# A change to a kernel

A Trainium2 kernel in raw Bass. Each change is traced through the code before it is run; then its result is given, and at the end why.

## The inputs

From the reference program:

~~~python
D_MODEL = 1024
BATCH = 1
SEQ = 256
DEPTH = 2
N_A_LAYERS = DEPTH // 2
N_B_LAYERS = DEPTH - N_A_LAYERS
CHUNK = 128
A_EXPAND = 2
A_WIDTH = A_EXPAND * D_MODEL
A_GROUPS = 16
A_GROUP_DIM = A_WIDTH // A_GROUPS
HEAD_DIM = 64
N_Q_HEADS = D_MODEL // HEAD_DIM
N_KV_HEADS = max(1, N_Q_HEADS // 8)
Q_PER_KV = N_Q_HEADS // N_KV_HEADS
B_WIDTH = N_Q_HEADS * HEAD_DIM
KV_WIDTH = N_KV_HEADS * HEAD_DIM
WINDOW = 128
ROPE_THETA = 10000.0
EPS = 1e-5
N_MIXERS = 2
N_RET_LAYERS = (DEPTH + 1) // 2
N_MLA_LAYERS = DEPTH // 2
DN_ALPHA = (2.0 * DEPTH) ** 0.25
DN_BETA = (8.0 * DEPTH) ** -0.25
LN_EPS = 1e-5
ROPE_BASE = 10000.0
RET_HEADS = 4
RET_DK = D_MODEL // RET_HEADS
RET_DV = 2 * RET_DK
RET_HK = RET_HEADS * RET_DK
RET_HV = RET_HEADS * RET_DV
RET_IN = 2 * RET_HK + 2 * RET_HV
RET_CHUNK = 128
MLA_HEADS = 8
MLA_NOPE = 128
MLA_ROPE = 64
MLA_VDIM = 128
MLA_Q_RANK = 384
MLA_KV_RANK = 256
MLA_IN = MLA_Q_RANK + MLA_KV_RANK + MLA_ROPE
MLA_QBLOCK = 128
PEER_HEADS = 8
def setup_inputs(seed=0):
    out = dict(first_inputs(seed))
    for name, value in second_inputs(seed + 1).items():
        if name != "x":
            out[name + "_2"] = value
    return out
def setup_inputs(seed=0):
    import zlib
    import numpy as np
    out = dict(_drawn_inputs(seed))
    spreads = {}
    factors = {'a_norm_g': 5.345,
     'a_ln_g': 8.0,
     'a_ln_b': 8.0,
     'a_bs': 8.0,
     'kv_norm_g': 8.0,
     'b_kv': 4.573,
     'b_norm_g': 8.0,
     'b_bq': 8.0,
     'b_sinks': 3.894,
     'ret_gn_g_2': 8.0,
     'ret_gn_b_2': 8.0,
     'mla_q_norm_2': 8.0,
     'mla_kv_norm_2': 8.0,
     'peer_u_2': 2.94}
    for name, (base, spread) in spreads.items():
        noise = np.random.default_rng([zlib.crc32(name.encode()), seed]).standard_normal(out[name].shape)
        drawn = base * np.exp(spread * noise) if base else spread * noise
        out[name] = __import__('jax').numpy.asarray(drawn.astype(out[name].dtype))
    for name, factor in factors.items():
        out[name] = (out[name] * factor).astype(out[name].dtype)
    return out
~~~

## The kernel

This version passes the check below. Parts that the changes do not touch are left out, as marked.

~~~python
from contextlib import ExitStack
import numpy as np
import concourse.bass as bass
from concourse import mybir
P = 128
T = 256
NB = T // P
D = 1024
DC = D // P
W_A = 2048
RING = 2
SPLIT = 4
GATED = 23
SPAN = 39
MERGED = 3
# ... lines 16 to 62 left out
def groups_of(n):
    return range((n - GATED) * GROUPS // SPAN, (n + 1 - GATED) * GROUPS // SPAN)
# ... lines 65 to 70 left out
SLAB0, N_SLABS = first_index(SLAB_STAGES)
X0, _ = first_index(X_STAGES)
SLABS = dict(SLAB_STAGES)
XTILES = dict(X_STAGES)
def gives_tile(name, n):
    if name in ("u0", "u1") or name in ("pq0", "pq1") and n >= MERGED:
# ... lines 77 to 94 left out
def build(nc, h_kept, slabs, x_in, cols_in, rows_in, ws_in, keys_in, pos_row, pos_col, rope_in, diff_in, out):
# ... lines 96 to 99 left out
    with ctx:
        def sb(name, shape, dt=f32):
            return ctx.enter_context(nc.sbuf_tensor(name, shape, dt))
        made = {}
        def sem(name):
            if name not in made:
                made[name] = ctx.enter_context(nc.semaphore(name))
            return made[name]
# ... lines 108 to 114 left out
        w_hi = sb("w_hi", [P, SPLIT, 1024], f32r)
        w_lo = sb("w_lo", [P, SPLIT, 1024], f32r)
        hT_both = sb("hT_both", [P, DC, 2, T], f32r)
        hT_hi, hT_lo = hT_both[:, :, 0, :], hT_both[:, :, 1, :]
# ... lines 119 to 138 left out
        GG = [ctx.enter_context(nc.psum_tensor(f"GG{i}", [P, 2, 512], f32)) for i in range(2)]
        G = [GG[i // 2][:, i % 2, :] for i in range(4)]
# ... lines 141 to 245 left out
        assert GATED * 512 <= 22528 and GATED + SPAN <= 62
        gate16 = picksT[:, 2, :].bitcast(mybir.dt.float16).rearrange("p (a t) -> p a t", a=2)
        picks = picksT[:, :, :].rearrange("p a t -> p (a t)").rearrange("p (b a k) -> p b a k", b=NB, a=3)
        def parts_of(m):
            pair = GG[m % 2]
            return pair[:, :, 0:T], pair[:, :, T:2 * T]
        def pair_taken(l, m):
            return sem(f"pair_taken{l}_{m % 2}"), m // 2
        QUERIES = SLABS["pq0"] - MERGED
        assert all((SLAB0[f"pq{l}"] + MERGED) % 4 == 0 for l in range(2))
# ... lines 256 to 263 left out
        hi_ready = sem("hi_ready")
        split_ready = sem("split_ready")
        half_done = sem("half_done")
# ... lines 267 to 279 left out
        def at(n, size):
            return bass.ds(n * size, size) if not isinstance(n, int) else slice(n * size, (n + 1) * size)
# ... lines 282 to 293 left out
        def g_tile(eng, stage, j, n):
            s = SLAB0[stage] + j
            eng.wait_ge(half_done, n * 2 + 2 * (SLAB0[stage] + 1))
            return G[s % 4], g_free[s % 4]
        def w_tile(eng, stage, g, b):
# ... lines 299 to 301 left out
            else:
                eng.wait_ge(half_done, 2 * (SLAB0[stage] + WIDE[stage] * (g + 1)))
# ... lines 304 to 314 left out
        def _(sp):
            def load(slot, half, slab):
                cols1024 = slice(half * 1024, (half + 1) * 1024)
# ... lines 318 to 333 left out
            for i in range(2 * NB):
                b, half = i // 2, slice(i % 2 * 512, (i % 2 + 1) * 512)
# ... lines 336 to 339 left out
        def _(pe):
# ... lines 341 to 355 left out
            def triple(out, stationary, moving, start, stop):
                (a_hi, a_lo), (b_hi, b_lo) = stationary, moving
                nc.tensor.matmul(out, a_hi, b_hi, start=start, stop=False, skip_group_check=True)
                nc.tensor.matmul(out, a_hi, b_lo, start=False, stop=False, skip_group_check=True)
                return nc.tensor.matmul(out, a_lo, b_hi, start=False, stop=stop, skip_group_check=True)
            def wide_half(stage, g, p, half, src, blocks, parts=range(2)):
                q = 2 * ((SLAB0[stage] + g * WIDE[stage] + p) % 2) + half
                for i in parts:
                    c = 4 * p + 2 * half + i
                    for b in blocks:
                        last = triple(G[wide_slab(stage, g, b) % 4][:, :],
                                      [x[:, c, b * P:(b + 1) * P] for x in src],
                                      [x[:, q, i * 512:(i + 1) * 512] for x in (w_hi, w_lo)],
                                      c == 0, c == 4 * WIDE[stage] - 1)
                return last
            def project_wide(stage, src, ready=None, first=0, needed=lambda p, half: 2 * p + half + 1, following=None):
# ... lines 372 to 376 left out
                for g in range(first, groups):
# ... lines 378 to 380 left out
                    for p in range(per - 2 if tail else per):
                        for half in range(2):
                            inputs_ready(g, p, half)
                            wide_half(stage, g, p, half, src, range(NB)).then_inc(half_done, 1)
                    if tail:
# ... lines 386 to 390 left out
                        for p, half in ((per - 2, 0), (per - 2, 1), (per - 1, 0)):
                            wide_half(stage, g, p, half, src, [1]).then_inc(half_done, 1)
                        wide_half(stage, g, per - 1, 1, src, [1], [0])
                        following()
                        wide_half(stage, g, per - 1, 1, src, [1], [1]).then_inc(half_done, 1)
            def lead_part(s, out, b, chunks, src, rounded, rest, first, final, between=None, transposed=None, by_kind=False):
                hi, lo = [x[:, :, b * P:(b + 1) * P] for x in src]
                def rounded_parts(half):
                    pe.wait_ge(hi_ready, 2 * s + half + 1)
                    for n, (c, part) in enumerate(chunks[half]):
                        if c % 4 == 0:
                            pe.wait_ge(sem(rounded), 2 * b + c // 4 + 1)
                        nc.tensor.matmul(out, hi[:, c, :], w_hi[:, 2 * (s % 2) + half, part],
                                         start=first and half == 0 and n == 0, stop=False, skip_group_check=True)
                def rest_of_weights(half, stop=False):
                    q = half_ready(s, 0, half)
                    for c, part in chunks[half]:
                        nc.tensor.matmul(out, hi[:, c, :], w_lo[:, q, part], start=False,
                                         stop=stop and (c, part) == chunks[half][-1], skip_group_check=True)
                def rest_of_activations(half):
                    for c, part in chunks[half]:
                        if c % 4 == 0:
                            rest(2 * b + c // 4)
                        last = nc.tensor.matmul(out, lo[:, c, :], w_hi[:, 2 * (s % 2) + half, part], start=False,
                                                stop=final and c == DC - 1 and transposed is None, skip_group_check=True)
                    if b == 1:
                        last.then_inc(half_done, 1)
                if transposed is not None:
                    for half in range(2):
                        rounded_parts(half)
                    rest_of_weights(0)
# ... lines 422 to 424 left out
                    rest_of_weights(1, final)
                    transposed(1)
                elif b == 0:
                    for half in range(2):
                        rounded_parts(half)
                    rest_of_weights(0)
                    if between is None:
                        rest_of_weights(1)
                    for half in range(2):
                        rest_of_activations(half)
                    if between is not None:
                        between()
                        rest_of_weights(1)
                elif by_kind:
                    for half in range(2):
                        rounded_parts(half)
                    for half in range(2):
                        rest_of_weights(half)
                    for half in range(2):
                        rest_of_activations(half)
                else:
                    for half in range(2):
                        rounded_parts(half)
                        rest_of_weights(half)
                        rest_of_activations(half)
            def lead_wide(stage, src, transpose_second, rounded, rest, by_slab=False):
                for p, b in ((0, 0), (0, 1), (1, 0), (1, 1)) if by_slab else ((0, 0), (1, 0), (0, 1), (1, 1)):
                    if p == 0:
                        bank_free(wide_slab(stage, 0, b), 0)
                    chunks = [[(4 * p + 2 * half + i, slice(i * 512, (i + 1) * 512)) for i in range(2)] for half in range(2)]
# ... lines 455 to 459 left out
            def project_slab(s, r, src, k, rows, between=None):
# ... lines 461 to 463 left out
                for half in range(2):
                    if half and between is not None:
                        between()
                    q = half_ready(s, r, half)
                    kh = (k + 1) // 2
                    for i in range(kh if half == 0 else k - kh):
                        c = half * kh + i
                        for a in range(2):
                            act = [x[:, c, a * P:(a + 1) * P] if rows else x[:, c, :] for x in src]
                            w = [x[:, q, i * 256:(i + 1) * 256] if rows else x[:, q, i * 256 + a * P:i * 256 + (a + 1) * P]
                                 for x in (w_hi, w_lo)]
                            last = triple(bank[:, a * T:(a + 1) * T], act if rows else w, w if rows else act,
                                          c == 0 and a == 0, c == k - 1)
                    last.then_inc(half_done, 1)
            def lead_rows(stage, src, transpose_second, rounded, rest):
                for b in range(NB):
                    for s in (SLAB0[stage], SLAB0[stage] + 1):
                        if b == 0:
                            bank_free(s, 0)
                        chunks = [[(4 * half + i, slice(i * T, (i + 1) * T)) for i in range(4)] for half in range(2)]
                        lead_part(s, G[s % 4][:, b * T:(b + 1) * T], b, chunks, src, rounded, rest, b == 0, True,
                                  transposed=transpose_second if b == 0 and s > SLAB0[stage] else None)
            def project_merged(l, m):
                s0, pair = SLAB0[f"pq{l}"] + MERGED, m % 2
                s = s0 + m
                if m < 2:
                    for i in range(2):
# ... lines 491 to 506 stand in the diff
                    project_slab(s0 + j, r, src, k, rows)
            def project_rows(stage, src, k):
                project(stage, src, k, True)
            def project_cols(stage, src, k):
                project(stage, src, k, False)
            def x_begin(stage, i):
                x = X0[stage] + i
                if x >= 4:
                    pe.wait_ge(x_free[x % 4], x // 4)
                return X[x % 4]
            def transpose_rows(stage, src, chunks=DC, tiles=None):
                for i in range(XTILES[stage]) if tiles is None else tiles:
                    tile = x_begin(stage, i)
                    for a in range(min(2, chunks - 2 * i)):
                        for b in range(NB):
                            c = 2 * i + a
                            last = nc.tensor.transpose(tile[:, a * T + b * P:a * T + (b + 1) * P],
                                                       src[:, b, c * P:(c + 1) * P], ident[:, :])
                    last.then_inc(x_full, 1)
            def transpose_block(stage, src, ready, b, halves=(0, 1)):
                for i in halves:
                    pe.wait_ge(sem(ready), 2 * b + i + 1)
                    tile = x_begin(stage, 2 * b + i)
                    for c in range(4):
                        o = (4 * i + c) * P
                        last = nc.tensor.transpose(tile[:, c * P:(c + 1) * P], src[:, b, o:o + P], ident[:, :])
# ... lines 533 to 542 left out
            def release_used():
                for stage, i in used:
                    pe.wait_ge(x_full, X0[stage] + i + 1)
                    pe.sem_inc(half_done, 1)
# ... lines 547 to 616 left out
            def gate_chunk(n):
# ... lines 618 to 622 left out
                for a in range(2):
                    last = triple(G[s % 4][:, a * T:(a + 1) * T],
                                  [x[:, q, (c % 4) * 256 + a * P:(c % 4) * 256 + (a + 1) * P] for x in (w_hi, w_lo)],
                                  [x[:, c, :] for x in hT], c == 0 and a == 0, c == DC - 1)
                if c % 4 == 3:
                    last.then_inc(half_done, 1)
# ... lines 629 to 645 left out
            def b_scores(k, tile):
                if k < 4:
                    x_read(pe, "b_qtr", k)
                heads, queries, keys = ((range(4 * k, 4 * k + 4), slice(0, P), P) if k < 4 else
                                        (range(2 * k - 8, 2 * k - 6), slice(P, T), T))
                nc.tensor.matmul(tile[:, :].rearrange("p (a k) -> p a k", k=keys), ident_r[:, :],
                                 bc(B_mask_r[:, T - keys:], 1, len(heads)), start=True, stop=False, skip_group_check=True)
                for a, hd in enumerate(heads):
                    last = nc.tensor.matmul(tile[:, a * keys:(a + 1) * keys], B_qT[:, hd // 2, queries],
                                            kT[hd % 2][:, hd // 8, 0:keys], start=False, stop=True, skip_group_check=True)
# ... lines 656 to 662 left out
            def b_values(k, tile):
# ... lines 664 to 666 left out
                for a in range(4):
                    parts = [(2 * (4 * i + a) + e, kc) for e in range(2) for kc in range(b + 1)]
                    for n, (hd, kc) in enumerate(parts):
                        probs = B_pT0[:, hd, :] if b == 0 else B_pT1[:, hd, kc, :]
                        last = nc.tensor.matmul(tile[:, a * P:(a + 1) * P], v_of(kc, hd), probs,
                                                start=(n == 0), stop=(n == len(parts) - 1))
# ... lines 673 to 709 left out
            def experts(l):
                lead_rows(f"pq{l}", hT, lambda i: transpose_block(f"p_tr{l}", h, f"h_mix{l}", 1, [i]), f"rounded_p_tr{l}",
                          lambda i: x_read(pe, f"p_tr{l}", i))
                def scores(i):
                    b, part = SCORES[i]
                    if part == 1:
                        s = SLAB0[f"pq{l}"] + 2
                        pe.wait_ge(g_free[s % 4], tiles_before(s) + 1)
                    if part:
                        pe.wait_ge(sem(f"summed{l}"), 2 * part + 1 - MERGED + 1)
# ... lines 720 to 725 left out
                project_slab(SLAB0[f"pq{l}"] + 2, 0, hT, DC, False)
# ... lines 727 to 745 left out
                for n in range(GATED - 1):
                    project_merged(l, QUERIES + n)
# ... lines 748 to 756 left out
                def gates(x):
# ... lines 758 to 761 left out
                    for q in range(4):
                        to = X[gate_bank(l, x % 2)][:, q * P:(q + 1) * P]
                        nc.tensor.matmul(to, hot[:, 3 + x % 2, q, :], hot[:, x % 3, q, :], start=True, stop=False,
                                         skip_group_check=True)
                        last = nc.tensor.matmul(to, hot[:, 5 + x % 2, q, :], hot[:, x % 3, q, :], start=False, stop=True,
                                                skip_group_check=True)
                    last.then_inc(x_full, 1)
                w0 = X0[f"p_w{l}"]
                for n in range(GATED - 1, 64):
                    project_merged(l, QUERIES + n)
                    for x in groups_of(n) if GATED <= n < GATED + SPAN else []:
# ... lines 773 to 776 left out
                def v_tile(j, a, i, start, stop):
                    b, d = i // 2, i % 2
                    act = [x[:, (2 * j + a) % 4, b * P:(b + 1) * P] for x in hT]
                    w = [x[:, 2 * ((s0 + j) % 2) + a, d * 512:(d + 1) * 512] for x in (w_hi, w_lo)]
                    return triple(X[(y0 + i) % 4][:, :], act, w, start, stop)
                def v_slab(j, r, first):
                    for a in range(2):
# ... lines 784 to 787 left out
                        last.then_inc(half_done, 1)
# ... lines 789 to 802 left out
                for d in range(2):
                    for j, a in ((2, 0), (2, 1), (3, 0), (3, 1)):
# ... lines 805 to 807 left out
                        elif d:
                            last.then_inc(half_done, 1)
                pe.wait_ge(x_full, y0 + 4)
                pe.sem_inc(half_done, 1)
# ... lines 812 to 827 left out
            def keys_values(n, tile):
                q = 2 * (SLAB0[f"m_kv{n // 4}"] % 2) + n // 2 % 2
                for a in range(2):
                    part = tile[:, a * T:(a + 1) * T]
                    for c in range(2):
                        w0 = (2 * (n % 2) + c) * T
                        first, final = (a, c) == (0, 0), c == 1
                        if n % 2 == 0:
                            last = triple(part, [x[:, q, w0 + a * P:w0 + (a + 1) * P] for x in (w_hi, w_lo)],
                                          [x[:, c, :] for x in cT], first, final)
                        else:
                            last = triple(part, [x[:, c, a * P:(a + 1) * P] for x in cT],
                                          [x[:, q, w0:w0 + T] for x in (w_hi, w_lo)], first, final)
# ... lines 841 to 863 left out
            for j in range(SLABS["m_q"]):
                for half in range(2):
# ... lines 866 to 873 left out
                    for c in range(3):
                        for a in range(2):
                            o = tile[:, a * T:(a + 1) * T]
                            if j == 0:
                                last = triple(o, [x[:, 2 + c, a * P:(a + 1) * P] for x in cT],
                                              [x[:, q, c * T:(c + 1) * T] for x in (w_hi, w_lo)],
                                              c == 0 and a == 0, c == 2)
                            else:
                                last = triple(o, [x[:, q, c * T + a * P:c * T + (a + 1) * P] for x in (w_hi, w_lo)],
# ... lines 883 to 913 left out
            def out_half(p, half, parts=(0, 1)):
                if 0 in parts:
                    half_ready(SLAB0["m_out"] + p, 0, half)
                    x_read(pe, f"m_v{2 * p + half}")
                if (p, half, parts[0]) == (0, 0, 0):
                    for b in range(NB):
                        bank_free(wide_slab("m_out", 0, b), 0)
                last = wide_half("m_out", 0, p, half, (M_oTh, M_oTl), range(NB), parts)
                if 1 in parts:
                    last.then_inc(half_done, 1)
# ... lines 924 to 932 left out
        def _(act):
# ... lines 934 to 947 left out
            def split_half(s, half, r=0):
                j = s % 2
                act.wait_ge(slab_loaded[j][half], r * 32 + 16 * (s // 2 + 1))
                n = 2 * s + half - SPLIT
                if n >= 0:
                    act.wait_ge(half_done, r * 8 + (n + 1))
                n = columns_of(s)
                nc.scalar.activation(w_hi[:, 2 * j + half, 0:n], ring[j][:, half * 1024:half * 1024 + n],
                                     ACT.Copy).then_inc(hi_ready, 1)
            def split(s, r=0):
                for half in range(2):
                    split_half(s, half, r)
# ... lines 960 to 972 left out
            def only_split(stage, first=0, count=None):
                for _ in slabs_of(stage, first, count):
                    pass
# ... lines 976 to 997 left out
            def seam(stage, name, following, first=None):
# ... lines 999 to 1005 left out
                if following:
                    split_half(s0, 0)
                root_block(name, 0)
                if following:
                    split_half(s0, 1)
                    split_half(s0 + 1, 0)
                if first is not None:
                    first()
                if following:
                    split_half(s0 + 1, 1)
# ... lines 1016 to 1084 left out
            split_half(0, 0)
            act.wait_ge(sem("cols_loaded"), 16)
            round_tile("a_tr", hT_hi, 0, "a_g")
            split_half(0, 1)
            root_block("a", 1)
            round_tile("a_tr", hT_hi, 1, "a_g")
            split_half(1, 0)
            round_tile("a_tr", hT_hi, 2, "a_g")
            round_tile("a_tr", hT_hi, 3, "a_g")
            split_half(1, 1)
# ... lines 1095 to 1125 left out
            for i in range(8):
                s = SLAB0["a_g"] + i
                act.wait_ge(half_done, 2 * (s + 1))
# ... lines 1129 to 1147 left out
            split_half(SLAB0["b_q"] + RING, 0)
            round_tile("b_tr", hKV_hi, 0, "kv_g", "rounded_kv", "b_rest")
            split_half(SLAB0["b_q"] + RING, 1)
            round_tile("b_tr", hKV_hi, 1, "kv_g", "rounded_kv", "b_rest")
            split_half(SLAB0["b_q"] + 1 + RING, 0)
            round_tile("b_tr", hKV_hi, 2, "kv_g", "rounded_kv", "b_rest")
            split_half(SLAB0["b_q"] + 1 + RING, 1)
# ... lines 1155 to 1171 left out
            def last_gates():
                take_gates([3])
                split_half(SLAB0["b_out"] + 1, 1)
            attention("b", True, then={
                ("t", 0): lambda: split_half(SLAB0["b_g"] + 3, 0), ("t", 1): lambda: split_half(SLAB0["b_g"] + 3, 1),
                ("t", 3): lambda: split_half(SLAB0["b_out"], 0), ("t", 5): lambda: split_half(SLAB0["b_out"], 1),
                ("t", 7): lambda: split_half(SLAB0["b_out"] + 1, 0), ("s", 11): lambda: take_gates([1, 2]),
# ... lines 1179 to 1196 left out
                                     ACT.Copy).then_inc(free, 1)
            root("gn", 8)
            take_cols("r_g", R_g, ACT.Silu, first=1, count=2)
            for n in range(3, 8):
                take_cols("r_g", R_g, ACT.Silu, first=n, count=1)
                for i in (2 * n - 6, 2 * n - 5) if n < 6 else (n,):
                    act.wait_ge(sem("r_times"), i + 1)
                    x = X0["r_yt"] + i
                    nc.scalar.activation(flat(R_yh[:, 2 * i:2 * i + 2, :]), X[x % 4][:, :], ACT.Copy
                                         ).then_inc(sem("r_rounded"), 1)
            seam("r_out", "mix0", "pq0", lambda: round_block("p_tr0", hT_hi, 0))
            def experts(l):
                round_block(f"p_tr{l}", hT_hi, 1)
                act.wait_ge(sem(f"h_mix{l}"), 2 * NB)
                act.dma_start(flat(keysT), keys_in[l]).then_inc(sem(f"keys_loaded{l}"), 16)
                act.dma_start(h_kept.rearrange("(b p) d -> p b d", p=P), h[:, :, :]).then_inc(sem(f"h_kept{l}"), 16)
                split_half(SLAB0[f"pq{l}"] + RING, 0)
                split_half(SLAB0[f"pq{l}"] + RING, 1)
                def take_query_columns():
                    for i in range(2):
                        tile, free = x_tile(act, f"p_qt{l}", i)
                        nc.scalar.activation(flat(K_q[:, 2 * i:2 * i + 2, :]), tile[:, :], ACT.Copy).then_inc(free, 1)
                def take_scores(tiles):
                    for i in tiles:
                        b, part = SCORES[i]
                        tile, free = x_tile(act, f"p_s{l}", i)
# ... lines 1223 to 1239 stand in the diff
                                             ).then_inc(sem(f"queries{l}"), 1)
                        act.wait_ge(sem(f"queries{l}"), n + 1)
                        act.sem_inc(free, 1)
                    else:
                        nc.scalar.activation(flat(K_q)[:, at(n, 512)], tile[:, :], ACT.Copy).then_inc(free, 1)
                    if n == 3:
                        take_query_columns()
                    if n == 4:
                        take_scores(range(4))
                    if n == 6:
                        take_scores(range(4, 6))
# ... lines 1251 to 1257 stand in the diff
                def ones(x):
# ... lines 1259 to 1265 stand in the diff
                    if n == 13:
                        act.wait_ge(sem(f"top{l}"), 1)
                        nc.scalar.activation(picks[:, 0, 2, :], picks[:, 0, 2, :], ACT.Exp).then_inc(sem(f"gates{l}"), 1)
                    if n in (16, 17):
                        ones(keysT[:, 8 * (n - 16):8 * (n - 16) + 8, :])
                    if n == TOPPED:
                        act.wait_ge(sem(f"top{l}"), 2)
                        nc.scalar.activation(picks[:, 1, 2, :], picks[:, 1, 2, :], ACT.Exp).then_inc(sem(f"gates{l}"), 1)
                    if n == GATED - 3:
                        for part in range(2):
                            ones(K_s[:, 0, part * 8:part * 8 + 8, :])
                x_read(act, f"p_kt{l}")
                act.wait_ge(sem(f"h_kept{l}"), 16)
                w0 = X0[f"p_w{l}"]
                def hot1(x):
                    if x % 3 == 2:
                        return
                    if x > 2:
                        act.wait_ge(x_full, w0 + x - 2)
                    for q in range(4):
                        last = nc.scalar.activation(hot[:, x % 3, q, :], iota[:, :], ACT.Abs,
                                                    bias=picksT[:, 0, 4 * x + q:4 * x + q + 1], scale=-1.0)
                    last.then_inc(sem(f"distance{l}"), 1)
                    act.wait_ge(sem(f"distance{l}"), hot1_count(x))
                    nc.scalar.activation(hot[:, x % 3, :, :], hot[:, x % 3, :, :], ACT.Relu, bias=1.0,
                                         scale=-1.0).then_inc(sem(f"hot1_{l}"), 1)
                def gelu_in_place(j, n):
                    act.wait_ge(sem(f"summed{l}"), QUERIES + n + 1)
# ... lines 1294 to 1309 stand in the diff
                            hot1(x + 3)
                act.wait_ge(x_full, w0 + GROUPS)
                act.dma_start(h[:, :, :], h_kept.rearrange("(b p) d -> p b d", p=P)).then_inc(sem(f"h_back{l}"), 16)
                for n in range(GATED + SPAN, 64):
                    if n == 63:
                        act.wait_ge(half_done, 2 * SLAB0[f"v{l}"] - 1)
                        x_read(act, f"p_w{l}")
                        for j in range(4):
# ... lines 1318 to 1326 stand in the diff
                only_split(f"v{l}", 40, 20)
                if l == 0:
                    seam("v0", "ffn0", "m_in", lambda: round_block("m_tr", hT_hi, 0))
                else:
                    seam("v1", "ffn1", None)
            experts(0)
            round_block("m_tr", hT_hi, 1)
            norm_weights("mix1", lnw)
            def round_latents(stage, i, chunks):
                tile, _ = x_tile(act, stage, i)
                for a, c in enumerate(chunks):
                    last = nc.scalar.activation(M_cTh[:, c, :], tile[:, a * T:(a + 1) * T], ACT.Copy, scale=col("m_kvg", c))
                last.then_inc(sem(f"rounded_{stage}"), 1)
            def latent_norm(name, r, a, z):
                act.wait_ge(sem(f"var_{name}"), 1)
                nc.scalar.activation(rstd[:, r:r + NB], rstd[:, r:r + NB], ACT.Sqrt).then_inc(sem(f"std_{name}"), 1)
                act.wait_ge(sem(f"inverse_{name}"), 1)
                for b in range(NB):
                    nc.scalar.activation(M_cn[:, b, a:z], M_c[:, b, a:z], ACT.Copy, scale=rstd[:, r + b:r + b + 1]
                                         ).then_inc(sem(f"{name}_ready"), 1)
            def take_keys_values(stage, i, n):
                tile, free = x_tile(act, stage, i)
                if n % 2 == 0:
                    nc.scalar.activation(flat(M_kn[:, n:n + 2, :]), tile[:, :], ACT.Copy).then_inc(free, 1)
                else:
                    nc.scalar.activation(M_v[:, :, (n - 1) * P:(n + 1) * P], tile[:, :].rearrange("p (b n) -> p b n", b=NB),
                                         ACT.Copy).then_inc(free, 1)
                if n > 5:
                    split_half(SLAB0["m_out"] + 1, n - 6)
# ... lines 1356 to 1373 left out
            split_half(SLAB0["m_q"] + 1, 0)
            take_keys_values("m_kv", 2, 2)
            take_keys_values("m_kw", 0, 3)
            split_half(SLAB0["m_q"] + 1, 1)
# ... lines 1378 to 1382 left out
            for i in range(4):
# ... lines 1384 to 1386 left out
                if i == 1:
                    split_half(SLAB0["m_kv1"], 0)
                if i == 2:
                    take_T("m_qrt", M_qrT, float(P + ROPE) ** -0.5, (1,))
                    split_half(SLAB0["m_kv1"], 1)
            split_half(SLAB0["m_out"], 0)
            attention("m", False, M_oTh, {
                **{("k", i): lambda i=i: take_keys_values(f"m_k{i}", 0, 4 + i) for i in range(4)},
                ("s", 3): lambda: split_half(SLAB0["m_out"], 1),
                ("t", 6): lambda: split_half(SLAB0["m_out"] + 2, 0), ("t", 7): lambda: split_half(SLAB0["m_out"] + 2, 1)})
# ... lines 1397 to 1399 left out
        def _(dve):
# ... lines 1401 to 1406 left out
            def stats(name, rows, centered, gathered=None, middle=None):
                k = 0
                parts = []
                for r in rows:
# ... lines 1411 to 1414 left out
                    parts.append((k, m))
# ... lines 1416 to 1418 left out
                for i, (k, m) in enumerate(parts):
# ... lines 1420 to 1522 left out
            def rest_half(s, half):
                dve.wait_ge(hi_ready, 2 * s + half + 1)
                V.tensor_tensor(w_lo[:, 2 * (s % 2) + half, :], ring[s % 2][:, half * 1024:(half + 1) * 1024],
                                w_hi[:, 2 * (s % 2) + half, :], ALU.subtract).then_inc(split_ready, 1)
            def attention(name, sinks, prepare, take_values, taken_at, then={}, taken_ahead={}):
                def maximum(k):
                    s, row = units[name][k]
                    m = slice(row, row + s.shape[1])
# ... lines 1531 to 1539 left out
                def normalize(k):
                    s, row = units[name][k]
                    m = slice(row, row + s.shape[1])
# ... lines 1543 to 1625 left out
            for b in range(NB):
                parts = [slice(q * 1024, (q + 1) * 1024) for q in range(2)]
                banks = [XX[q][:, :, :].rearrange("p a n -> p (a n)") for q in range(2)]
                for part, bank in zip(parts, banks):
                    last = V.tensor_scalar(bank, A_v[:, b, part], mv[:, b, 0:1], rstd[:, b:b + 1], ALU.subtract, ALU.mult)
                link(last)
                for part, bank in zip(parts, banks):
                    last = V.tensor_tensor(bank, bank, A_lng[:, part], ALU.mult)
                link(last)
                for part, bank in zip(parts, banks):
# ... lines 1636 to 1647 left out
            for i in range(8):
                s = SLAB0["a_g"] + i
                two = slice(2 * i, 2 * i + 2)
# ... lines 1651 to 1743 left out
            def r_v_rest(i):
# ... lines 1745 to 1747 left out
                part = slice(g * 512, (g + 1) * 512)
# ... lines 1749 to 1789 left out
            def r_rest(i):
                x, two = X0["r_yt"] + i, slice(2 * i, 2 * i + 2)
# ... lines 1792 to 1806 left out
                if i:
                    r_rest(i - 1)
            r_rest(7)
            first = add_first("r_out", ALPHA)
            dve.wait_ge(sem("lnw_loaded"), 16 * 3)
            for b in range(NB):
                tiles = [first[b], add_part("r_out", ALPHA, 1, b, (lambda: rest_tile("p_tr0", *hT, 0)) if b else None)]
                norm_block("mix0", tiles, lnw, b, (lambda: rest_tile("p_tr0", *hT, 1)) if b else None)
            def top16(src, best, index, keep_up):
                n, width = len(src), src[0].shape[1]
                for k in range(2):
                    for i in range(n):
                        last = V.max(best[:, i, 8 * k:8 * k + 8], src[i])
                    link(last)
                    keep_up(n * (0.072 + 0.00105 * width) + 0.03)
                    for i in range(n):
                        last = V.max_index(index[:, i, 8 * k:8 * k + 8], best[:, i, 8 * k:8 * k + 8], src[i])
                    link(last)
                    keep_up(n * (0.128 + 0.0011 * width) + 0.03)
                    if k == 0:
                        for i in range(n):
                            last = V.match_replace(src[i], best[:, i, 0:8], src[i], LOWEST)
                        link(last)
                        keep_up(n * (0.128 + 0.0011 * width) + 0.03)
            def experts(l):
                rest_block(f"p_tr{l}", *hT, 1)
                V.memset(big[:, GATED * 512:22528], 1.0).then_inc(sem(f"ungated{l}"), 1)
# ... lines 1834 to 1839 stand in the diff
                        dve.wait_ge(sem(f"summed{l}"), m + 1)
                        dve.sem_inc(pair_taken(l, m)[0], 1)
                sum_parts(0)
                sum_parts(1)
                passed, summed = [0.0], [2]
                def due(m):
                    return 7.3 + 5.55 * (m - 2) + 1.7 * ((m >= 4) + (m >= 6))
                def keep_up(us):
                    passed[0] += us
                    while passed[0] >= due(summed[0]) and summed[0] <= QUERIES + TOPPED:
                        sum_parts(summed[0])
                        passed[0] += 0.8
                        summed[0] += 1
                def top_scores(b, tiles):
                    for i in tiles:
                        x_read(dve, f"p_s{l}", i)
                    a, z = 4 * SCORES[tiles[0]][1], 4 * SCORES[tiles[-1]][1] + 4
                    top16([K_s[:, b, i, :] for i in range(a, z)], K_tops[b][:, a:z, :], K_ius[b][:, a:z, :], keep_up)
                top_scores(0, (0, 1))
                top_scores(1, (2, 3))
                top_scores(0, (4,))
                top_scores(1, (5,))
                top_scores(0, (6,))
                top_scores(1, (7,))
                for b in range(NB):
                    V.tensor_copy(K_if, K_ius[b])
                    tops = K_tops[b].rearrange("p (n c) k -> p n c k", c=2)
# ... lines 1867 to 1875 left out
                    for c, (op, amount) in enumerate([(ALU.logical_shift_right, 4), (ALU.bitwise_and, 15)]):
# ... lines 1877 to 1882 left out
                        for heads in (slice(0, 4), slice(4, 8)):
# ... lines 1884 to 1893 left out
                while summed[0] <= QUERIES + TOPPED:
# ... lines 1895 to 1912 left out
                for m in range(summed[0] + 1, QUERIES + GATED - 1):
# ... lines 1914 to 1931 left out
                def hot1(x):
# ... lines 1933 to 1937 left out
                    t = slice(4 * x, 4 * x + 4)
                    V.tensor_tensor(hot[:, 2, :, :], bc(counting, 1, 4), bc(picksT[:, 0, t], 2, NKEYS), ALU.is_equal
                                    ).then_inc(sem(f"hot1v_{l}"), 1)
                def times_gelu(n):
                    dve.wait_ge(sem(f"gelu{l}"), n + (1 - GATED))
                    (taken, before), tile = pair_taken(l, QUERIES + n), parts_of(QUERIES + n)[0]
# ... lines 1944 to 1946 left out
                def times_gates(x):
                    tile = w0 + x
                    dve.wait_ge(x_full, tile + 1)
                    t = slice(4 * x, 4 * x + 4)
# ... lines 1951 to 1955 left out
                sum_parts(QUERIES + GATED - 1)
# ... lines 1957 to 1959 left out
                for n in range(GATED - 2, GATED):
                    taken, before = pair_taken(l, QUERIES + n)
                    dve.wait_ge(taken, before + 1)
                for n in range(GATED, GATED + SPAN):
                    sum_parts(QUERIES + n)
# ... lines 1965 to 1973 left out
                for n in range(GATED + SPAN, 63):
                    sum_parts(QUERIES + n)
# ... lines 1976 to 1980 left out
                sum_parts(QUERIES + 63)
# ... lines 1982 to 1988 left out
                def rest_of_weights(j, it):
                    slot = (s0 + j // 2) % RING
                    dve.wait_ge(hi_ready, it * 4 + (2 * s0 + j + 1))
                    V.tensor_tensor(w_lo[:, 2 * slot + j % 2, :], ring[slot][:, (j % 2) * 1024:(j % 2 + 1) * 1024],
                                    w_hi[:, 2 * slot + j % 2, :], ALU.subtract).then_inc(split_ready, 1)
                dve.wait_ge(split_ready, 2 * (s0 + RING))
                with dve.Fori(1, 32) as it:
                    for j in range(4):
                        dve.wait_ge(half_done, it * 4 + (2 * s0 + j - 3))
                        gated(j, it * 4 + j)
                        rest_of_weights(j, it)
# ... lines 2000 to 2017 left out
            def latent_stats(n, parts):
                s = SLAB0["m_in"] + n
                dve.wait_ge(g_free[s % 4], tiles_before(s) + 1)
                for i, (to, at, width) in enumerate(parts):
                    last = V.bn_stats(to, M_c[:, i // (len(parts) // NB), at:at + width])
                link(last)
            def last_latent_stats():
                s = SLAB0["m_in"] + 2
                dve.wait_ge(half_done, 2 * (s + 1))
# ... lines 2027 to 2030 left out
            def latent_variance(name, r, gathered):
                for b, parts in enumerate(gathered):
                    last = V.bn_aggr(mv[:, b, :], parts)
# ... lines 2034 to 2072 left out
            def m_rest(i):
                tile, free = x_tile(dve, f"m_v{i}", 0)
                dve.wait_ge(sem("rounded_m"), i + 1)
                two = slice(2 * i, 2 * i + 2)
# ... lines 2077 to 2088 left out
        def _(pool):
# ... lines 2090 to 2100 left out
            def split(first, last):
                def one(s, r):
                    j, n = s % 2, columns_of(s)
                    for half in range(2):
                        pool.wait_ge(hi_ready, r * 8 + (2 * s + half + 1))
                        Q.tensor_tensor(w_lo[:, 2 * j + half, 0:n], ring[j][:, half * 1024:half * 1024 + n],
                                        w_hi[:, 2 * j + half, 0:n], ALU.subtract).then_inc(split_ready, 1)
# ... lines 2108 to 2115 left out
            pool.wait_ge(hi_ready, 1)
            Q.tensor_tensor(w_lo[:, 0, :], ring[0][:, 0:1024], w_hi[:, 0, :], ALU.subtract).then_inc(split_ready, 1)
# ... lines 2118 to 2134 left out
            pool.wait_ge(half_done, 2 * SLAB0["b_q"])
            pool.wait_ge(split_ready, 2 * (SLAB0["b_q"] + RING))
            for i, (a, part) in enumerate(((B_kTe, slice(64, P)), (B_kTo, slice(0, 64)), (B_vz, slice(0, P)))):
# ... lines 2138 to 2144 left out
            pool.wait_ge(half_done, 2 * SLAB0["m_in"])
            pool.wait_ge(split_ready, 2 * (SLAB0["m_in"] + RING))
            for i, (a, part) in enumerate(((M_krTe, slice(64, P)), (M_krTo, slice(0, 64)))):
# ... lines 2148 to 2151 left out
def kernel(**inputs):
# ... lines 2153 to 2203 left out
    for name, n in SLAB_STAGES:
        if name[0] in "uv" and name[1] in "01":
            part = (u_slabs if name[0] == "u" else v_slabs)(int(name[1]))
        elif name.startswith("pq"):
# ... lines 2208 to 2224 left out
    def pair(w, b, l):
        return np.concatenate([a[w][l], a[b][l]])
    row_parts = {
        "ln_g": a["a_ln_g"], "ln_b": a["a_ln_b"], "bs": a["a_bs"], "bq": a["b_bq"], "bkv": a["b_kv"],
        "sinks": a["b_sinks"], "decay": a["ret_log1m_decay_2"], "invf_row": inv_freq(ROPE), "fin_g": a["final_norm_g"],
        "mix0": pair("ln_mix_g_2", "ln_mix_b_2", 0), "ffn0": pair("ln_ffn_g_2", "ln_ffn_b_2", 0),
        "mix1": pair("ln_mix_g_2", "ln_mix_b_2", 1), "ffn1": pair("ln_ffn_g_2", "ln_ffn_b_2", 1),
# ... lines 2232 to 2254 left out
~~~

## The check

Each version is built for the chip and then run in the instruction-level simulator with its race detector on. The run must end, and the outputs must be finite and agree with the reference within bounds. A version can fail by a data race, a semaphore race, a deadlock, NaN or inf, wrong values, a read of memory that it has not written, or a refusal by the build. The simulator fills memory that was never written with NaN and refuses most reads of bytes that still belong to an earlier tile.

## Change 1, to the kernel above

~~~diff
--- before.py
+++ after.py
@@ -491,16 +491,29 @@
                         pe.wait_ge(g_free[2 * pair + i], tiles_before(s0 + 2 * pair + i))
                 else:
                     pe.wait_ge(*pair_taken(l, m))
-                for half in range(2):
+                def parts(half):
+                    return [(4 * half + i, a, slice(i * 256 + a * P, i * 256 + (a + 1) * P)) for i in range(4) for a in range(2)]
+                def rounded_weights(half):
+                    pe.wait_ge(hi_ready, 2 * s + half + 1)
+                    for c, a, w in parts(half):
+                        last = nc.tensor.matmul(GG[pair][:, a, :], w_hi[:, 2 * (s % 2) + half, w],
+                                                hT_both[:, c, :, :].rearrange("p s t -> p (s t)"),
+                                                start=c == 0, stop=False, skip_group_check=True)
+                    if half == 1:
+                        last.then_inc(sem(f"crossed{l}"), 1)
+                def rest_of_weights(half):
                     q = half_ready(s, 0, half)
-                    parts = [(4 * half + i, a, slice(i * 256 + a * P, i * 256 + (a + 1) * P)) for i in range(4) for a in range(2)]
-                    for c, a, w in parts:
-                        nc.tensor.matmul(GG[pair][:, a, :], w_hi[:, q, w], hT_both[:, c, :, :].rearrange("p s t -> p (s t)"),
-                                         start=c == 0, stop=False, skip_group_check=True)
-                    for c, a, w in parts:
+                    for c, a, w in parts(half):
                         last = nc.tensor.matmul(GG[pair][:, a, 0:T], w_lo[:, q, w], hT_hi[:, c, :], start=False,
                                                 stop=c == DC - 1, skip_group_check=True)
                     last.then_inc(half_done, 1)
+                rounded_weights(0)
+                if m == QUERIES + 63:
+                    rest_of_weights(0)
+                rounded_weights(1)
+                if m < QUERIES + 63:
+                    rest_of_weights(0)
+                rest_of_weights(1)
             def project(stage, src, k, rows, count=None):
                 s0, n = SLAB0[stage], SLABS[stage] if count is None else count
                 for j, r in rounds(n):
@@ -1223,17 +1236,19 @@
                         nc.scalar.activation(flat(K_s[:, b, 4 * part:4 * part + 4, :]), tile[:, :], ACT.Copy
                                              ).then_inc(free, 1)
                 def copy_part(m):
-                    act.wait_ge(half_done, 2 * (SLAB0[f"pq{l}"] + MERGED + m + 1))
+                    act.wait_ge(sem(f"crossed{l}"), m + 1)
                     if m:
                         act.wait_ge(sem(f"summed{l}"), m)
                     nc.scalar.activation(addend[:, :, :], parts_of(m)[1], ACT.Copy).then_inc(sem(f"part_copied{l}"), 1)
                 for n in range(8):
+                    if n >= MERGED:
+                        copy_part(n - MERGED)
                     if n:
                         split(SLAB0[f"pq{l}"] + n + RING)
                     if n < MERGED:
                         tile, free = g_tile(act, f"pq{l}", n % 4, n)
                     if n >= MERGED:
-                        copy_part(n - MERGED)
+                        pass
                     elif n < 2:
                         nc.scalar.activation(K_rows[:, :, 2 * n:2 * n + 2, :].rearrange("p b c k -> p b (c k)"),
                                              tile[:, :].rearrange("p (b n) -> p b n", b=NB), ACT.Copy
@@ -1251,7 +1266,8 @@
                 def gelu(n):
                     m = QUERIES + n
                     copy_part(m)
-                    split_half(SLAB0[f"u{l}"] + n + RING, 1)
+                    for half in range(2):
+                        split_half(SLAB0[f"u{l}"] + n + RING, half)
                     act.wait_ge(sem(f"summed{l}"), m + 1)
                     nc.scalar.activation(big[:, at(n, 512)].rearrange("p (a t) -> p a t", a=2), parts_of(m)[0], ACT.Gelu
                                          ).then_inc(pair_taken(l, m)[0], 1)
@@ -1259,7 +1275,6 @@
                     nc.scalar.activation(x, bc(iota[:, :], 1, 8), ACT.Copy, bias=1.0, scale=0.0
                                          ).then_inc(sem(f"ungated{l}"), 1)
                 for n in range(GATED - 1):
-                    split_half(SLAB0[f"u{l}"] + n + RING, 0)
                     if n == 0:
                         take_scores(range(6, 8))
                     gelu(n)
@@ -1294,16 +1309,15 @@
                     tile = parts_of(QUERIES + n)[0]
                     nc.scalar.activation(tile, tile, ACT.Gelu).then_inc(sem(f"gelu{l}"), 1)
                 hot1(0)
-                split_half(SLAB0[f"u{l}"] + GATED - 1 + RING, 0)
                 gelu(GATED - 1)
                 for part in range(2):
                     ones(K_s[:, 1, part * 8:part * 8 + 8, :])
                 hot1(1)
                 hot1(2)
                 for n in range(GATED, GATED + SPAN):
-                    split_half(SLAB0[f"u{l}"] + n + RING, 0)
                     copy_part(QUERIES + n)
-                    split_half(SLAB0[f"u{l}"] + n + RING, 1)
+                    for half in range(2):
+                        split_half(SLAB0[f"u{l}"] + n + RING, half)
                     gelu_in_place(n, n)
                     for x in groups_of(n):
                         if x + 3 < GROUPS:
@@ -1318,9 +1332,9 @@
                             nc.scalar.activation(hT_hi[:, j, :], big[:, at(j, T)], ACT.Copy).then_inc(sem(f"gated_hi{l}"), 1)
                         split(SLAB0[f"u{l}"] + n + RING)
                     copy_part(QUERIES + n)
-                    gelu_in_place(n, n)
                     if n < 63:
                         split(SLAB0[f"u{l}"] + n + RING)
+                    gelu_in_place(n, n)
                 only_split(f"v{l}", 0, 40)
                 act.wait_ge(sem(f"gated_split{l}"), 40)
                 norm_weights(f"ffn{l}", ffn_w)
@@ -1834,6 +1848,7 @@
                 def sum_parts(m):
                     first = parts_of(m)[0]
                     to = first if m >= QUERIES else K_q[:, 2 * (MERGED + m):2 * (MERGED + m) + 2, :]
+                    dve.wait_ge(half_done, 2 * (SLAB0[f"pq{l}"] + MERGED + m + 1))
                     dve.wait_ge(sem(f"part_copied{l}"), m + 1)
                     V.tensor_tensor(to, first, addend[:, :, :], ALU.add).then_inc(sem(f"summed{l}"), 1)
                     if m < QUERIES:
~~~

### Trace

1. The diff, hunk by hunk.
 - `project_merged`: the per-half loop becomes `rounded_weights(half)` (`w_hi` against `hT_both`, all 512 columns of both banks of `GG[pair]`, then `crossed{l}` +1 after half 1) and `rest_of_weights(half)` (`w_lo` against `hT_hi`, columns 0:T of the same banks, then `half_done` +1).
 - `copy_part`: waits on `crossed{l}` instead of `half_done`; reads `parts_of(m)[1]`, writes `addend`.
 - ACT loop over 8: `copy_part(n - MERGED)` moves ahead of `split`.
 - `gelu`, the GATED loop, the GATED..SPAN loop: both `split_half` calls move behind `copy_part`.
 - Last loop: `split` moves ahead of `gelu_in_place`.
 - DVE `sum_parts`: gains a wait on `half_done`.

2. Arithmetic of the new matmul order. Per bank a, `rounded_weights(0)` starts with c = 0 and `start=c == 0`; c = 1..7 accumulate over 512 columns. `rest_of_weights` adds to columns 0:T with `start=False`. For m < QUERIES + 63 the order is rounded 0, rounded 1, rest 0, rest 1. Each bank has one start, issued first on each bank, and the later adds do not clear it. Operands keep the old shapes: 128 stationary columns, 512 moving columns or 256, fp32 output within one 2 KiB bank. The sum is the same set of products.

3. Are the weights ready? `rounded_weights` waits `hi_ready` for `2 * s + half + 1`, the value ACT reaches after splitting that half. `w_lo` is still guarded by `half_ready(s, 0, half)`, whose body is left out but which served the same purpose before. Slot reuse: `split_half` waits `half_done` at n + 1 with n = 2s + half - 4, and `half_done` rises after `rest_of_weights(half)`, which follows both readers of that half. Closed.

4. Does the ACT reordering deadlock? Take n = 3: `copy_part(0)` needs `crossed` = 1, so PE needs `hi_ready` through slab pq+3. That slab was split at n = 1 (n + RING = 3), before. At n = 7, `copy_part(4)` needs slab pq+7, split at n = 5, and `summed` = 4, from `sum_parts(3)`. That needs `part_copied` 4 (n = 6) and `half_done` for slab pq+6, whose rest needs `split_ready` for a slab split at n = 4. No cycle.
 The DVE pacing: eight sources of width 128 give about 1.68 + 2.18 + 2.18 + 1.68 = 7.72, above `due(2)` = 7.3, so `sum_parts(2)` is emitted inside `top_scores(0, (0, 1))`, whose score tiles ACT takes at n = 4. It does not lie behind a later split.

5. The gelu loops. In `gelu(n)` the splits of slab u+n+2 wait `half_done` for slab u+n, which is m itself; PE reaches it from weights split two trips back. Then `summed` m + 1 depends on `half_done` for m and `part_copied` m + 1, both already attainable. At n = 0 `take_scores(range(6, 8))` now precedes the first half of slab u+2. The PE placement of those scores is in left-out lines; before the change the second half of slab u+2 already followed them, so PE could not have needed that whole slab first. Nothing printed makes a cycle.

6. Last trip, m = QUERIES + 63. ACT waits `half_done` at `2 * SLAB0[v] - 1`, the first half of the last u slab, then overwrites `hT_hi[:, 0:4]`. PE here issues rounded 0, rest 0, rounded 1, rest 1, so the increment comes after every read of chunks 0..3; rounded 1 and rest 1 read chunks 4..7 only. The special case closes this.

7. `addend` and the DVE side. ACT rewrites `addend` for m only after `summed` reaches m, that is after DVE read it for m - 1. DVE reads columns 0:T after `half_done` covers slab pq+MERGED+m, and `addend` after `part_copied` m + 1. The added wait replaces the one that `copy_part` used to carry for it. `crossed{l}` is raised only by PE, in order. No semaphore ambiguity.

8. What does ACT touch when `crossed` arrives? `pair[:, :, T:2 * T]` with `GG` shaped [128, 2, 512] fp32: columns 256..511 of bank a = 0 and bank a = 1, all 128 partitions. Each a is 512 × 4 = 2048 bytes, a whole bank. Once `crossed` rises, PE goes on, with no wait on ACT, to `rest_of_weights(0)` and `rest_of_weights(1)`, writing `GG[pair][:, a, 0:T]`: columns 0..255 of the same two banks, same partitions. Bytes are disjoint, banks are not.

9. Is anything keeping them apart? PE's only waits in that stretch are `half_ready(s, 0, 0)` and `half_ready(s, 0, 1)`, concerning weight data. ACT's only waits in `copy_part` are `crossed` ≥ m + 1 and `summed` ≥ m, the latter about the previous m. The removed `half_done` wait demanded both halves of slab pq+MERGED+m finished, so PE had left this pair before ACT read. The DVE wait added in `sum_parts` orders DVE after PE, not ACT after PE. `pair_taken` guards only m + 2.
 At m = 0: after the 16 rounded matmuls, 16 matmuls of 256 columns follow while ACT starts its copy of 512 elements per partition. A middle m repeats this; at the last m the eight matmuls of `rest_of_weights(1)` still overlap.

10. Is that a fault when columns differ? The Trainium skill's PSUM page says a TensorE write and a ScalarE read in one bank × quadrant collide even on disjoint columns of the bank; the hardware raises `PSUM_COLLISION`, does not arbitrate, and colliding readers get wrong data. All four quadrants are shared here. The access pair is unordered on every trip, beginning with m = 0 for l = 0.

11. Weighing: the sums, weight slots, `hT_hi` overwrite, `addend` and wait graph hold on the printed lines. The unordered ACT read against PE writes in the same two banks of `GG[m % 2]` holds on every trip and is met first at `copy_part(0)`. The forecast is a data race in the form of a PSUM bank conflict. The remaining doubt is whether the detector judges by bank or only by bytes.

Verdict before the run: it fails with a data race (chance of passing: 17 in 100).

### Result

The version failed with a data race.

~~~text
PsumBankConflict: PSUM bank conflict (core 0): Activation READ(GG0) and the earlier PE WRITE(GG0) both use PSUM bank 0, partitions 0-31, and nothing orders them: the earlier instruction is PE instruction #3280 and engine Activation is only synchronized with PE instructions through #3265.
Prior Instruction I-3588 :  PE Matmult out=[dt.float32@GG0_set:[[1024, 128], [1, 256]]] in=[dt.float32r@hT_both_set+3584:[[4096, 128], [1, 256]], dt.float32r@w_lo_set+1792:[[4096, 128], [1, 128]]] start_tensor_calc=False stop_tensor_calc=True tile_size=(128, 128) tile_position=(0, 0) 
Current Instruction I-12803 : ACT Activation wait:S[crossed0]>=1 out=[dt.float32@addend_set:[[512, 128], [1, 512]]] in=[dt.float32@GG0_set+256:[[1024, 128], [512, 2], [1, 256]], 0, 1, 0] func=ActivationFunctionType.Copy  update:S[part_copied0]++1
~~~

## Why change 1 failed

Another version passed the same check. Against the failing version (the hunks that bear on the fault; 4 others are left out):

~~~diff
--- before.py
+++ after.py
@@ -499,8 +499,6 @@
                         last = nc.tensor.matmul(GG[pair][:, a, :], w_hi[:, 2 * (s % 2) + half, w],
                                                 hT_both[:, c, :, :].rearrange("p s t -> p (s t)"),
                                                 start=c == 0, stop=False, skip_group_check=True)
-                    if half == 1:
-                        last.then_inc(sem(f"crossed{l}"), 1)
                 def rest_of_weights(half):
                     q = half_ready(s, 0, half)
                     for c, a, w in parts(half):
@@ -1236,19 +1234,17 @@
                         nc.scalar.activation(flat(K_s[:, b, 4 * part:4 * part + 4, :]), tile[:, :], ACT.Copy
                                              ).then_inc(free, 1)
                 def copy_part(m):
-                    act.wait_ge(sem(f"crossed{l}"), m + 1)
+                    act.wait_ge(half_done, 2 * (SLAB0[f"pq{l}"] + MERGED + m + 1))
                     if m:
                         act.wait_ge(sem(f"summed{l}"), m)
                     nc.scalar.activation(addend[:, :, :], parts_of(m)[1], ACT.Copy).then_inc(sem(f"part_copied{l}"), 1)
                 for n in range(8):
-                    if n >= MERGED:
-                        copy_part(n - MERGED)
                     if n:
                         split(SLAB0[f"pq{l}"] + n + RING)
                     if n < MERGED:
                         tile, free = g_tile(act, f"pq{l}", n % 4, n)
                     if n >= MERGED:
-                        pass
+                        copy_part(n - MERGED)
                     elif n < 2:
                         nc.scalar.activation(K_rows[:, :, 2 * n:2 * n + 2, :].rearrange("p b c k -> p b (c k)"),
                                              tile[:, :].rearrange("p (b n) -> p b n", b=NB), ACT.Copy
@@ -1848,7 +1845,6 @@
                 def sum_parts(m):
                     first = parts_of(m)[0]
                     to = first if m >= QUERIES else K_q[:, 2 * (MERGED + m):2 * (MERGED + m) + 2, :]
-                    dve.wait_ge(half_done, 2 * (SLAB0[f"pq{l}"] + MERGED + m + 1))
                     dve.wait_ge(sem(f"part_copied{l}"), m + 1)
                     V.tensor_tensor(to, first, addend[:, :, :], ALU.add).then_inc(sem(f"summed{l}"), 1)
                     if m < QUERIES:
~~~

`rounded_weights(1)` raises `crossed{l}` when the 512-column matmuls end, but PE still has sixteen `rest_of_weights` matmuls to issue into `GG[pair][:, a, 0:T]`, with no wait on ACT. `copy_part(0)` waits only for `crossed0` ≥ 1 and reads `parts_of(m)[1]`, columns 256 to 511 of both banks of `GG0`. The bytes differ; the banks and all four quadrants are shared.

The message fits by count. ACT is synchronized through #3265; eight matmuls of `rest_of_weights(0)` and seven of the second half make #3280. Its operands, `hT_both_set+3584` (c = 7) and `w_lo_set+1792` (q = 1, i = 3, a = 0), are that write.

The deciding rule, in the message and the Trainium skill's PSUM page alike, is order per bank × quadrant, not per byte. The repair drops the `crossed` increment and returns `half_done` for `2 * (SLAB0[f"pq{l}"] + MERGED + m + 1)` to `copy_part`; the second half's increment sits on the last rest matmul, so this cures the fault. With ACT ordered again, DVE is ordered through `part_copied`, and its own wait can go.

A chip could be harmed too, wherever the two accesses overlap in time: that page measures a TensorE write against a ScalarE read raising `PSUM_COLLISION`, disjoint columns included, with mostly wrong data read. This kernel on a chip: not run.

The trace in hindsight. The forecast was right, and by the true cause. Steps 8 to 10 decided it: the read of columns 256 to 511, the sixteen later matmuls with no wait on ACT, and the bank × quadrant rule. Recounted, one claim is false: step 9 says that at the last m the eight matmuls of `rest_of_weights(1)` still overlap, and steps 10 and 11 say the pair is unordered on every trip. At n = 63 ACT runs `split(SLAB0[f"u{l}"] + n + RING)` before `copy_part(QUERIES + n)`, and its second `split_half` waits `half_done` for both halves of the last u slab, so that copy is ordered after every rest matmul. The fault at m = 0 does not depend on this. Step 1 is also loose: in `gelu` and the SPAN loop the half-1 `split_half` already stood behind `copy_part`, and only the half-0 call moved. Step 4's pacing (7.72 against 7.3) holds arithmetically, but its eight sources and width 128 rest on `SCORES` and the shape of `K_s`, both left out; step 5's PE placement of scores and the bodies of `half_ready` in steps 3 and 9 are left out as well. The result settles the doubt of step 11: the detector judges by bank, naming bank 0, partitions 0-31. It does not settle the deadlock reasoning of steps 4 and 5.

To carry over. When a wait is moved to an earlier increment so that another engine may read part of a PSUM tile sooner, list every matmul still issued after that increment and compare by bank and quadrant, not by columns.
